# A change to a kernel

A Trainium2 kernel in raw Bass. Each change is traced through the code before it is run; then its result is given, and at the end why.

## The inputs

From the reference program:

~~~python
D_MODEL = 1024
BATCH = 1
SEQ = 512
DEPTH = 2
N_MIXERS = 2
N_SSM_LAYERS = (DEPTH + 1) // 2
N_ATTN_LAYERS = DEPTH // 2
SSM_EXPAND = 2
D_INNER = SSM_EXPAND * D_MODEL
SSM_HEAD_DIM = 64
SSM_HEADS = D_INNER // SSM_HEAD_DIM
SSM_GROUPS = 8
SSM_STATE = 128
SSM_CONV = 4
SSM_CHUNK = 128
SSM_CONV_DIM = D_INNER + 2 * SSM_GROUPS * SSM_STATE
SSM_IN_DIM = 2 * D_INNER + 2 * SSM_GROUPS * SSM_STATE + SSM_HEADS
ATTN_HEAD_DIM = 64
ATTN_HEADS = D_MODEL // (2 * ATTN_HEAD_DIM)
ATTN_V_DIM = 2 * ATTN_HEAD_DIM
Q_BLOCK = 128
D_FF = 2816
FFN_CONV = 3
RMS_EPS = 1e-6
kernel_name = "hybrid_ssd_diffattn_convffn"
_drawn_inputs = setup_inputs
def setup_inputs(seed: int = 0) -> dict:
    key = jax.random.key(seed)
    ks = jax.random.split(key, 24)
    f32 = jnp.float32
    def nrm(k, shape, scale):
        return jax.random.normal(k, shape, f32) * scale
    NS, NA = N_SSM_LAYERS, N_ATTN_LAYERS
    dt0 = jnp.exp(jax.random.uniform(ks[4], (NS, SSM_HEADS), f32, math.log(1e-3), math.log(1e-1)))
    return {
        "x": nrm(ks[0], (BATCH, SEQ, D_MODEL), 1.0),
        "ssm_w_in": nrm(ks[1], (NS, D_MODEL, SSM_IN_DIM), D_MODEL ** -0.5),
        "ssm_conv_w": nrm(ks[2], (NS, SSM_CONV, SSM_CONV_DIM), SSM_CONV ** -0.5),
        "ssm_conv_b": nrm(ks[3], (NS, SSM_CONV_DIM), 0.02),
        "ssm_dt_bias": dt0 + jnp.log(-jnp.expm1(-dt0)),
        "ssm_A_log": jnp.log(jax.random.uniform(ks[5], (NS, SSM_HEADS), f32, 1.0, 16.0)),
        "ssm_D": 1.0 + nrm(ks[6], (NS, SSM_HEADS), 0.1),
        "ssm_norm_g": 1.0 + nrm(ks[7], (NS, D_INNER), 0.1),
        "ssm_w_out": nrm(ks[8], (NS, D_INNER, D_MODEL), D_INNER ** -0.5),
        "attn_w_qkv": nrm(ks[9], (NA, D_MODEL, 3 * D_MODEL), D_MODEL ** -0.5),
        "attn_lambda_q1": nrm(ks[10], (NA, ATTN_HEAD_DIM), 0.1),
        "attn_lambda_k1": nrm(ks[11], (NA, ATTN_HEAD_DIM), 0.1),
        "attn_lambda_q2": nrm(ks[12], (NA, ATTN_HEAD_DIM), 0.1),
        "attn_lambda_k2": nrm(ks[13], (NA, ATTN_HEAD_DIM), 0.1),
        "attn_subln_g": 1.0 + nrm(ks[14], (NA, ATTN_V_DIM), 0.1),
        "attn_w_out": nrm(ks[15], (NA, D_MODEL, D_MODEL), D_MODEL ** -0.5),
        "norm_mix_pre": 1.0 + nrm(ks[16], (DEPTH, D_MODEL), 0.1),
        "norm_mix_post": 1.0 + nrm(ks[17], (DEPTH, D_MODEL), 0.1),
        "norm_ffn_pre": 1.0 + nrm(ks[18], (DEPTH, D_MODEL), 0.1),
        "norm_ffn_post": 1.0 + nrm(ks[19], (DEPTH, D_MODEL), 0.1),
        "ffn_w_up": nrm(ks[20], (DEPTH, D_MODEL, 2 * D_FF), D_MODEL ** -0.5),
        "ffn_conv_w": nrm(ks[21], (DEPTH, FFN_CONV, 2 * D_FF), FFN_CONV ** -0.5),
        "ffn_conv_b": nrm(ks[22], (DEPTH, 2 * D_FF), 0.02),
        "ffn_w_down": nrm(ks[23], (DEPTH, D_FF, D_MODEL), D_FF ** -0.5),
    }
def setup_inputs(seed=0):
    import zlib
    import numpy as np
    out = dict(_drawn_inputs(seed))
    spreads = {}
    factors = {}
    for name, (base, spread) in spreads.items():
        noise = np.random.default_rng([zlib.crc32(name.encode()), seed]).standard_normal(out[name].shape)
        drawn = base * np.exp(spread * noise) if base else spread * noise
        out[name] = __import__('jax').numpy.asarray(drawn.astype(out[name].dtype))
    for name, factor in factors.items():
        out[name] = (out[name] * factor).astype(out[name].dtype)
    return out
~~~

## The kernel

This version passes the check below. Parts that the changes do not touch are left out, as marked.

~~~python
import math
from contextlib import ExitStack, contextmanager
import numpy as np
import concourse.bass as bass
from concourse import mybir
F32 = mybir.dt.float32
F32R = mybir.dt.float32r
ALU = mybir.AluOpType
ACT = mybir.ActivationFunctionType
AX = mybir.AxisListType
P = 128
S = 512
NB = S // P
D = 1024
KC = D // P
# ... lines 16 to 19 left out
SSM_T, FFN_T = 4, 3
# ... lines 21 to 30 left out
SSMW = 4 * (SSM_T + 1) + 4
# ... lines 32 to 39 left out
        self.units, self.chunks, self.width, self.kind, self.prev = units, chunks, width, kind, prev
        self.U0 = prev.U0 + prev.units if prev else 0
        self.Q0 = prev.Q0 + prev.chunks if prev else 0
        self.before = {"in": 0, "out": 0}
# ... lines 44 to 46 left out
def phases():
    made, prev = [], None
    for units, chunks, width, kind in (
            (1 + 6 * NG, 1 + 6 * NG, KC * P, "in"), (2 * KC, KC, KC * P, "out"),
            (2 * FC, 2 * FC, KC * P, "in"), (2 * KC, KC, UW, "out"),
            (3 * NH, 3 * NH, KC * P, "in"), (KC, KC, KC * P, "out"),
            (2 * FC, 2 * FC, KC * P, "in"), (2 * KC, KC, UW, "out")):
# ... lines 54 to 56 left out
class Chain:
    def __init__(self, sem):
        self.sem, self.n, self.dyn = sem, 0, 0
    def __call__(self, ins):
        ins.then_inc(self.sem, 1)
# ... lines 62 to 66 left out
        first = self.n
# ... lines 68 to 72 left out
def trunk(nc, x_in, w_mix, w_sout, w_up0, w_dn0, w_qkv, w_aout, w_up1, w_dn1, params, lam_in, out):
    ctx = ExitStack()
    with ctx:
        MIX, SOUT, UP0, DN0, QKV, AOUT, UP1, DN1 = PH = phases()
        dram_of = dict(zip(PH, (w_mix, w_sout, w_up0, w_dn0, w_qkv, w_aout, w_up1, w_dn1)))
        def sb(name, shape, dt=F32, scope=ctx):
            return scope.enter_context(nc.sbuf_tensor(name, shape, dt))
        def sem(name):
# ... lines 81 to 86 stand in the diff
        lam_v = sb("lam_v", [P, 4 * DH])
        lam_p = sb("lam_p", [P, 2 * DH])
        lam_s = sb("lam_s", [P, 8])
        gsub = sb("gsub", [P, 1])
        slopes = sb("slopes", [P, NH])
        eps = sb("eps", [P, 1])
        ident = sb("ident", [P, P])
        ones = sb("ones", [P, P])
        mean_col = sb("mean_col", [P, 3])
# ... lines 96 to 99 left out
        diag_hi, diag_lo = sb("diag_hi", [P, NB, P], F32R), sb("diag_lo", [P, NB, P], F32R)
        ones_r = sb("ones_r", [P, P], F32R)
        r_pre = sb("r_pre", [P, S])
        ssq = sb("ssq", [P, S])
        sq = sb("sq", [P, 2, S])
        hn_lo = sb("hn_lo", [P, KC, S], F32R)
# ... lines 106 to 111 stand in the diff
            y_lo = sb("y_lo", [P, YC, S], F32R, scope=ssm)
            with ExitStack() as lap:
                acs_bc = sb("acs_bc", [P, HG, S], scope=lap)
                sb("early_hi", [P, HG, S], scope=lap)
                xc = sb("xc", [P, 2, S], scope=lap)
                bT = sb("bT", [P, S], scope=lap)
                cT = sb("cT", [P, S], scope=lap)
                ug_s = sb("ug_s", [P, SSM_T - 1 + S], scope=lap)
                cv_s = sb("cv_s", [P, S], scope=lap)
                btok = sb("btok", [P, NB, P], scope=lap)
                xdd = sb("xdd", [P, NB, HG, HD], scope=lap)
            y_hi = sb("y_hi", [P, YC, S], F32R, scope=ssm)
            sb("gap", [P, 1024], scope=ssm)
            with ExitStack() as lap:
                d_v = sb("d_v", [HS, S], scope=lap)
                d_e = sb("d_e", [HS, S], scope=lap)
                d_z = sb("d_z", [HS, S], scope=lap)
# ... lines 129 to 132 left out
                last_row = sb("last_row", [P, P], scope=lap)
# ... lines 134 to 143 left out
            nacs = sb("nacs", [P, NB, HS], scope=ssm)
            acs_tok = sb("acs_tok", [P, NB, HS], scope=ssm)
            wdec = sb("wdec", [P, NB, HS], scope=ssm)
            acs_g = sb("acs_g", [P, NB, HG], scope=ssm)
            ecs_bc = sb("ecs_bc", [P, HG, S], scope=ssm)
        with ExitStack() as ffn:
# ... lines 150 to 155 stand in the diff
            hb = sb("hb", [P, S], scope=ffn)
            fx_hi, fx_lo = sb("fx_hi", [P, 2, KC * P], F32R, scope=ffn), sb("fx_lo", [P, 2, KC * P], F32R, scope=ffn)
        with ExitStack() as att:
            o_hi = sb("o_hi", [P, NH, S], F32R, scope=att)
            o_lo = sb("o_lo", [P, NH, S], F32R, scope=att)
            qT = sb("qT", [P, 2, S], scope=att)
            kT = sb("kT", [P, 2, S], scope=att)
            vT = sb("vT", [P, 2, S], scope=att)
            vtok = sb("vtok", [P, 2, NB, P], scope=att)
            dist_i = sb("dist_i", [P, S], mybir.dt.int32, scope=att)
            dist = sb("dist", [P, S], scope=att)
            sc = sb("sc", [P, 2, 2, S], scope=att)
            pr = sb("pr", [P, 2, 2, S], scope=att)
            at = sb("at", [P, NB, S], scope=att)
            aT = sb("aT", [P, NB, S], scope=att)
            ob = sb("ob", [P, S], scope=att)
            osq = sb("osq", [P, S], scope=att)
            on = sb("on", [P, S], scope=att)
# ... lines 174 to 179 stand in the diff
        b_x = ctx.enter_context(nc.psum_tensor("b_x", [P, 2, S], F32))
        b_cb = ctx.enter_context(nc.psum_tensor("b_cb", [P, S], F32))
        b_y = ctx.enter_context(nc.psum_tensor("b_y", [P, 2, S], F32))
        scores_in = (b_x, b_y)
# ... lines 184 to 197 stand in the diff
        scaled, x_new, x_new_pool = sem("scaled"), sem("x_new"), sem("x_new_pool")
        hnhi_ready, hnlo_ready = sem("hnhi_ready"), sem("hnlo_ready")
        conv_ready = sem("conv_ready")
        dtv_ready, dtv_back, dt_ready, dt_back = (
            sem("dtv_ready"), sem("dtv_back"), sem("dt_ready"), sem("dt_back"))
        dt_in, dt_exp, al_exp, acs_ready, ecs_ready = (
            sem("dt_in"), sem("dt_exp"), sem("al_exp"), sem("acs_ready"), sem("ecs_ready"))
        dtr_ready, tok_ready, tot_ready, dec_in, dec_exp = (
            sem("dtr_ready"), sem("tok_ready"), sem("tot_ready"), sem("dec_in"), sem("dec_exp"))
        silu_ready = sem("silu_ready")
        trb_ready, trx_ready, cb_ready, st_ready, y_ready = (
            sem("trb_ready"), sem("trx_ready"), sem("cb_ready"), sem("st_ready"), sem("y_ready"))
        btok_ready, skip_ready, col_ready, seg_ready, seg_exp = (
            sem("btok_ready"), sem("skip_ready"), sem("col_ready"), sem("seg_ready"), sem("seg_exp"))
        xw_ready, cbm_ready, prev_ready, m_ready, cs_ready = (
            sem("xw_ready"), sem("cbm_ready"), sem("prev_ready"), sem("m_ready"), sem("cs_ready"))
        y_gated, ysq_ready, ysq_added, y_normed = (
            sem("y_gated"), sem("ysq_ready"), sem("ysq_added"), sem("y_normed"))
        yhi_ready, ylo_ready = sem("yhi_ready"), sem("ylo_ready")
        table_in = sem("table_in")
        gate_ready, hb_ready, hhi_ready, hlo_ready = (
            sem("gate_ready"), sem("hb_ready"), sem("hhi_ready"), sem("hlo_ready"))
        s_ready, s_taken, mx_ready, p_ready, a_ready, tr_ready, tr_copied = (
            sem("s_ready"), sem("s_taken"), sem("mx_ready"), sem("p_ready"),
            sem("a_ready"), sem("tr_ready"), sem("tr_copied"))
        pv_ready, ob_ready, on_ready, ohi_ready, olo_ready = (
            sem("pv_ready"), sem("ob_ready"), sem("on_ready"), sem("ohi_ready"), sem("olo_ready"))
        lam_dots, lam_exps, dist_made = sem("lam_dots"), sem("lam_exps"), sem("dist_made")
        ch = Chain(dve_done)
        N_CONST = 19
        MIX_CHAIN = 4 * (SSM_T - 1) + 10
        ATT_CHAIN = 2 * (4 * 3 + 4)
        order = ["pre0", "group"] + ["post1", "pre1", "post2", "pre2", "head"] + ["post3", "pre3", "post4"]
        norm_no, n = {}, 0
        for name in order:
# ... lines 233 to 238 stand in the diff
        def col(c):
            return par[:, bass.ds(c, 1)]
        WIDE = (UP0, QKV, UP1)
        def slot_of(ph, j):
            return (ph.U0 + j) % 2
        def halves_of(ph, j, first=False):
# ... lines 245 to 250 stand in the diff
            return w_hi[:, slot, 0:ph.width], w_lo[:, slot, 0:ph.width]
        def acc_of(ph, j):
            return bank[(ph.Q0 + j) % 2]
        def first_acc(ph, j):
            return (b_x if j >= 2 else b_y)[:, j % 2, :] if ph in WIDE else acc_of(ph, j)
        def aout_acc(j):
            return b_x[:, j - 2, :] if j in (2, 3) else acc_of(AOUT, j)
        def up_acc(ph, j, first=False):
# ... lines 259 to 265 stand in the diff
            sp.dma_start(raw[:, slot, 0:ph.width], dram_of[ph][j]).then_inc(raw_in[slot], 16)
# ... lines 267 to 284 stand in the diff
            pool.wait_ge(hi_made, ph.U0 + j + 1)
            nc.gpsimd.tensor_tensor(lo, raw[:, slot_of(ph, rep), 0:ph.width], hi.bitcast(F32),
# ... lines 287 to 295 stand in the diff
                k = PH.index(ph) + 1
                if k < len(PH):
                    split(eng, PH[k], j - ph.units, j - ph.units)
            else:
                split(eng, ph, j, j if rep is None else rep)
        def wait_bank(pe, ph, j):
# ... lines 302 to 304 left out
            elif ph is QKV and isinstance(j, int) and j in (4, 5):
                pe.wait_ge(evac["out"], pv.before["out"] + pv.chunks - 5 + j)
            elif isinstance(j, int) and j < 2:
                if pv is not None:
# ... lines 309 to 317 left out
        def product(acc, slot, c, hi, lo, first, last, weights=None):
# ... lines 319 to 323 left out
        def in_unit(pe, ph, j, rep):
            pe.wait_ge(lo_made, ph.U0 + j + 1)
            if ph in (UP0, UP1):
                wait_up_bank(pe, ph, j)
                acc = up_acc(ph, rep)
            else:
                wait_bank(pe, ph, j)
                acc = acc_of(ph, rep)
# ... lines 332 to 335 left out
        def norm_stat(squares, mean):
# ... lines 337 to 339 left out
            last.then_inc(stat_ready, 1)
        def norm_root(act, n):
            act.wait_ge(stat_ready, n + 1)
            nc.scalar.activation(root[:], b_norm[:, 0:NB], ACT.Sqrt, bias=eps[:]).then_inc(root_ready, 1)
        def norm_diag(dve, n, split=False):
            def on_diagonal(dst, r):
                return nc.vector.tensor_tensor(dst[:], ident[:].unsqueeze(1).to_broadcast([P, NB, P]),
                                               r.unsqueeze(2).to_broadcast([P, NB, P]), ALU.mult)
            dve.wait_ge(root_ready, n + 1)
            if not (isinstance(n, int) and n < 1):
                dve.wait_ge(diag_ready, n)
                dve.wait_ge(bc_ready, n)
            if not split:
                nc.vector.reciprocal(rcol[:], root[:]).then_inc(diag_ready, 1)
                return
            ch(nc.vector.reciprocal(rcol[:], root[:]))
            dve.wait_ge(dve_done, ch.value())
            ch(nc.vector.tensor_copy(rcol_hi[:], rcol[:]))
            dve.wait_ge(dve_done, ch.value())
            ch(nc.vector.tensor_tensor(rcol_lo[:], rcol[:], rcol_hi[:].bitcast(F32), ALU.subtract))
            ch(on_diagonal(diag_hi, rcol_hi[:].bitcast(F32)))
            dve.wait_ge(dve_done, ch.value())
            on_diagonal(diag_lo, rcol_lo[:].bitcast(F32)).then_inc(diag_ready, 1)
        def norm_bcast(pe, n, split=False):
# ... lines 364 to 376 left out
        def square(act, n, m, rep, src):
            if isinstance(m, int) and m < 2:
                if n and m == 0:
                    act.wait_ge(sq_added, (KC - 1) * n)
                elif n:
                    act.wait_ge(stat_ready, norm_before(n) + 1)
            else:
                act.wait_ge(sq_added, (KC - 1) * n + m - 1)
            return nc.scalar.activation(sq[:, rep % 2, :], src, ACT.Square)
        def add_square(pool, name, m, rep):
            n = sum_no[name]
            if isinstance(m, int) and m == KC - 1:
                return
            if isinstance(m, int) and m == 0:
                if n:
                    pool.wait_ge(stat_ready, norm_before(n) + 1)
            else:
                pool.wait_ge(sq_added, (KC - 1) * n + m)
            pool.wait_ge(sq_ready, KC * n + m + 1)
            if isinstance(m, int) and m == 0:
                nc.gpsimd.tensor_copy(ssq[:], sq[:, 0, :]).then_inc(sq_added, 1)
            else:
# ... lines 399 to 410 stand in the diff
        GAINS = {0: (None, (0, 0)), 1: ((0, 1), (0, 2)), 2: ((0, 3), (1, 0)), 3: ((1, 1), (1, 2)), 4: ((1, 3), None)}
        POOL_ADDS = {b: () for b in range(1, 4)}
        POOL_ADDS[4] = (1, 3, 5, 6)
        def wait_x(eng, b, m):
            by_pool = m in POOL_ADDS[b]
            n = sum(len(POOL_ADDS[k]) if by_pool else KC - len(POOL_ADDS[k]) for k in range(1, b))
            n += sum((k in POOL_ADDS[b]) == by_pool for k in range(m + 1))
# ... lines 418 to 428 stand in the diff
                wide_start(pe, b, nxt)
                return
            for j in range(2):
                pe.wait_ge(lo_made, nxt.U0 + j + 1)
            for c in range(KC):
                if c == KC - 1:
                    sum_stat(pe, f"pre{b}")
                pe.wait_ge(hnlo_ready, KC * b + c + 1)
                for j in range(2):
                    last = product(acc_of(nxt, j), slot_of(nxt, j), c, hn_hi[:, c, :], hn_lo[:, c, :],
# ... lines 439 to 441 left out
            norm_bcast(pe, norm_no[f"pre{b}"])
        def wide_start(pe, b, nxt):
            def chunk(j, c):
                return product(first_acc(nxt, j), 0, c, hn_hi[:, c, :], hn_lo[:, c, :], c == 0, c == KC - 1,
                               halves_of(nxt, j, True))
            pe.wait_ge(hnhi_ready, KC * b + 1)
            for j in range(4):
                pe.wait_ge(lo_made, nxt.U0 + j + 1)
                wh, wl = halves_of(nxt, j, True)
                nc.tensor.matmul(first_acc(nxt, j), wh[:, 0:P], hn_hi[:, 0, :], start=True, stop=False)
                nc.tensor.matmul(first_acc(nxt, j), wl[:, 0:P], hn_hi[:, 0, :], start=False, stop=False)
            pe.wait_ge(hnlo_ready, KC * b + 1)
            for j in range(4):
                nc.tensor.matmul(first_acc(nxt, j), halves_of(nxt, j, True)[0][:, 0:P], hn_lo[:, 0, :],
                                 start=False, stop=False)
            for c in range(1, KC - 2):
                pe.wait_ge(hnlo_ready, KC * b + c + 1)
                for j in range(4):
                    chunk(j, c)
            for n, j in enumerate((2, 3, 0, 1)):
                for c in (KC - 2, KC - 1):
# ... lines 463 to 478 stand in the diff
                if b:
                    wait_x(act, b, m)
                else:
# ... lines 482 to 488 stand in the diff
            else:
                norm_root(act, norm_no[f"pre{b}"])
                split_hi(act, nxt, 2, 2)
            act.wait_ge(bc_ready, norm_no[f"pre{b}"] + 1)
            nc.scalar.activation(r_pre[:], b_norm[:], ACT.Copy).then_inc(rpre_copied, 1)
        def boundary_pool(pool, b, nxt=None):
            def add(m):
                pool.wait_ge(scaled, sum(len(POOL_ADDS[k]) for k in range(1, b)) + POOL_ADDS[b].index(m) + 1)
                nc.gpsimd.tensor_tensor(x[:, m, :], x[:, m, :], mbuf[:, m, :], ALU.add).then_inc(x_new_pool, 1)
# ... lines 498 to 504 stand in the diff
        def boundary_dve(dve, b, nxt=None):
            def lo(m):
                dve.wait_ge(hnhi_ready, KC * b + m + 1)
                nc.vector.scalar_tensor_tensor(hn_lo[:, m, :], x[:, m, :], gain(*GAINS[b][1], m),
                                               hn_hi[:, m, :].bitcast(F32), ALU.mult, ALU.subtract
# ... lines 510 to 517 stand in the diff
                                                     b_norm[:], ALU.mult, ALU.mult)
                if m in POOL_ADDS[b]:
                    ins.then_inc(scaled, 1)
                else:
                    ch(ins)
                    made[m] = ch.value()
            made = {}
            if b:
                scale(0)
            for m in range(KC):
                if b and 1 < m and m + 1 < KC:
                    scale(m + 1)
                if b and m not in POOL_ADDS[b]:
                    dve.wait_ge(dve_done, made[m])
                    nc.vector.tensor_tensor(x[:, m, :], x[:, m, :], mbuf[:, m, :], ALU.add).then_inc(x_new, 1)
                if b and m == 0:
                    scale(1)
                if m and GAINS[b][1] is not None:
                    lo(m - 1)
                if b and m == 1:
                    scale(2)
            if GAINS[b][1] is not None:
                lo(KC - 1)
                if b:
                    split_lo_dve(dve, nxt, 4)
                norm_diag(dve, norm_no[f"pre{b}"])
                if not b:
                    split_lo_dve(dve, nxt, 2)
                dve.wait_ge(rpre_copied, b + 1)
        def out_halves_pe(pe, ph, i, hi, lo, tiles, ready=None, mid=None):
            for q in range(4):
                half, s = divmod(q, 2)
                pe.wait_ge(lo_made, ph.U0 + 4 * i + q + 1)
# ... lines 551 to 563 left out
        def sout_start(pe):
            def part(u, ks):
                m = u % 4
                for k in ks:
                    pe.wait_ge(ylo_ready, Y_ORDER.index(k) + 1)
# ... lines 569 to 571 left out
            def begin(u):
                pe.wait_ge(lo_made, SOUT.U0 + u + 1)
# ... lines 574 to 595 left out
            norm_bcast(pe, norm_no["group"] + NG - 1, split=True)
# ... lines 597 to 601 left out
                part(u, range(KC, YC)).then_inc(unit_done, 1)
        def out_chunk_act(act, ph, m, rep, b, units_before):
            act.wait_ge(unit_done, ph.U0 + units_before)
            if ph is SOUT and isinstance(m, int) and m < 4:
                acc = sout_acc(m)
            elif ph is AOUT and isinstance(m, int) and m < 4:
# ... lines 608 to 614 stand in the diff
                ahead(split, eng, ph, 4 * i + 2, 2)
            ahead(split, eng, ph, 4 * i + 3, 3)
# ... lines 617 to 625 stand in the diff
                chunk(2 * i + 1, 1, 4 * i + 4)
        def out_wholes(eng, ph, i, split, chunk, last=False):
# ... lines 628 to 636 stand in the diff
                chunk(2 * i + 1, 1, 2 * i + 2)
        def out_phase(eng, ph, body, split, chunk):
            n = KC // 2
            if ph is SOUT:
                for m in range(4):
                    ahead(split, eng, SOUT, 6 + m, m % 2)
                    chunk(m, m % 2, 5 + m)
                body(eng, ph, 2, split, chunk)
            elif ph is AOUT:
                ahead(split, eng, AOUT, 4, 4)
                chunk(0, 0, 1)
                ahead(split, eng, AOUT, 5, 5)
                for m in range(1, 4):
                    chunk(m, m % 2, m + 1)
                body(eng, ph, 2, split, chunk)
            else:
                body(eng, ph, 0, split, chunk)
                with eng.Fori(1, n - 1) as i:
                    body(eng, ph, i, split, chunk)
            body(eng, ph, n - 1, split, chunk, True)
        def out_phase_act(act, ph, body, b, nxt=None):
            nc.scalar.activation(spare[:], eps[:], ACT.Sqrt).then_inc(table_in, 1)
            act.wait_ge(table_in, b)
            out_phase(act, ph, body, split_hi, lambda m, rep, u: out_chunk_act(act, ph, m, rep, b, u))
            boundary_act(act, b, nxt)
        def out_phase_pool(pool, ph, body, b, nxt=None):
            def no_split(eng, ph, j, rep):
                return
            out_phase(pool, ph, body, no_split, lambda m, rep, u: add_square(pool, f"post{b}", m, rep))
            boundary_pool(pool, b, nxt)
        def out_phase_dve(dve, ph, b, nxt=None, first=2):
            dve.wait_ge(lo_made, ph.U0 + first)
            if first % 2:
                split_lo_dve(dve, ph, first)
            with dve.Fori((first + 1) // 2, ph.units // 2) as i:
# ... lines 672 to 678 stand in the diff
            dve.wait_ge(unit_done, ph.U0 + j + (3 if first and j < 2 else 1))
            if not (isinstance(n_conv, int) and n_conv == 0):
                dve.wait_ge(conv_ready, n_conv)
            acc = up_acc(ph, rep, first) if ph in (UP0, UP1) else acc_of(ph, rep)[:]
            nc.vector.tensor_tensor(ug[:, taps - 1:taps - 1 + S], acc[:], r_pre[:],
                                    ALU.mult).then_inc(evac["in"], 1)
            dve.wait_ge(evac["in"], ph.before["in"] + j + 1)
            ch(nc.vector.tensor_scalar(dst, ug[:, taps - 1:taps - 1 + S], col(wcol + taps - 1), col(wcol + taps),
                                       ALU.mult, ALU.add))
            if mid is not None:
                mid()
            for t in range(taps - 1):
                dve.wait_ge(dve_done, ch.value())
                ins = nc.vector.scalar_tensor_tensor(dst, ug[:, t:t + S], col(wcol + t), dst, ALU.mult, ALU.add)
# ... lines 693 to 717 left out
        def turn_pe(pe, g, first=False):
# ... lines 719 to 739 left out
        def mix_pe(pe, g, first=False):
# ... lines 741 to 777 left out
        def segments(act, g, first=False):
# ... lines 779 to 787 left out
        def squares_act(act, g):
            for jj in range(2):
                act.wait_ge(y_gated, 2 * g - 1 + jj)
                nc.scalar.activation(yt[:, jj, :], y_at(2 * g - 2 + jj), ACT.Square).then_inc(ysq_ready, 1)
        def take_btok(act, g, first=False):
# ... lines 793 to 796 left out
        def mix_act(act, g, first=False, last=False):
# ... lines 798 to 837 left out
            for jj in range(2):
                nc.scalar.activation(yt[:, jj, :], xc[:, jj, :], ACT.Copy,
                                     scale=col(SSM0 + SSMW * g + 4 * (SSM_T + 1) + jj)).then_inc(skip_ready, 1)
# ... lines 841 to 849 left out
            nc.scalar.activation(m_t[:], m_t[:], ACT.Exp, scale=-1.0).then_inc(seg_exp, 1)
# ... lines 851 to 855 left out
        def add_y_squares(pool, g):
            pool.wait_ge(ysq_ready, 2 * g)
            nc.gpsimd.tensor_tensor(yt[:, 0, :], yt[:, 0, :], yt[:, 1, :], ALU.add).then_inc(ysq_added, 1)
        def mix_pool(pool, g, first=False):
# ... lines 860 to 874 left out
        def y_gate_dve(dve, g):
# ... lines 876 to 880 left out
            for jj in range(2):
                dve.wait_ge(dve_done, ch.value() - 1 + jj)
                nc.vector.tensor_tensor(y_at(2 * g - 2 + jj), yt[:, jj, :], zs[:, jj, :], ALU.mult).then_inc(y_gated, 1)
        def y_norm_dve(dve, g):
            dve.wait_ge(bc_ready, norm_no["group"] + g)
# ... lines 886 to 892 left out
        def dt_dve(dve):
            def step(ins):
                ch(ins)
                dve.wait_ge(dve_done, ch.value())
# ... lines 897 to 909 left out
            nc.vector.scalar_tensor_tensor(dt_tok[:].rearrange("p c h -> p (c h)"), t_p[:], 2.0, t_v[:],
                                           ALU.mult, ALU.add).then_inc(dt_ready, 1)
        def acs_dve(dve):
# ... lines 913 to 915 left out
            dve.wait_ge(dve_done, ch.value())
# ... lines 917 to 920 left out
        def prev_dve(dve, g):
# ... lines 922 to 926 left out
            for c in range(1, NB - 1):
                dve.wait_ge(dve_done, ch.value())
# ... lines 929 to 931 left out
                dve.wait_ge(dve_done, ch.value())
# ... lines 933 to 941 left out
        def mix_dve(dve, g, first=False, last=False):
# ... lines 943 to 957 left out
            if first:
# ... lines 959 to 961 left out
                nc.vector.tensor_copy(acs_tok[:].rearrange("p c h -> p (c h)"),
                                      b_cb[:, 0:NB * HS]).then_inc(tok_ready, 1)
                dve.wait_ge(tok_ready, 1)
                nc.vector.tensor_copy(acs_g[:], acs_tok[:, :, 0:HG]).then_inc(col_ready, 1)
                dve.wait_ge(dve_done, ch.value())
# ... lines 967 to 972 left out
            nc.vector.tensor_tensor(zs[:, 0, :], acc_of(MIX, 5)[:], r_pre[:], ALU.mult).then_inc(evac["in"], 1)
            if first:
                dve.wait_ge(tot_ready, 1)
                nc.vector.tensor_tensor(wdec[:].rearrange("p c h -> p (c h)"), b_cb[:, 0:NB * HS],
                                        nacs[:].rearrange("p c h -> p (c h)"), ALU.add).then_inc(dec_in, 1)
            ahead(split_lo_dve, dve, MIX, 7 + 6 * g, 7)
            if first:
                dve.wait_ge(dec_exp, 1)
                ch(nc.vector.tensor_tensor(wdec[:], wdec[:], dt_tok[:], ALU.mult))
                dve.wait_ge(dve_done, ch.value())
# ... lines 983 to 985 left out
            nc.vector.tensor_tensor(zs[:, 1, :], acc_of(MIX, 6)[:], r_pre[:], ALU.mult).then_inc(evac["in"], 1)
# ... lines 987 to 1013 left out
        def y_split_dve(dve, ks):
            for k in ks:
                dve.wait_ge(yhi_ready, Y_ORDER.index(k) + 1)
# ... lines 1017 to 1052 left out
        def ffn_pool(pool, dn):
            pool.wait_ge(lo_made, dn.U0 + 2)
        def ffn_dve(dve, up, layer):
# ... lines 1056 to 1060 left out
            def pair(m, rep, gate=None, up_half=None, first=False):
                def lo(j, r):
                    return None if j is None else lambda: ahead(split_lo_dve, dve, up, j, j if isinstance(j, int) else r)
# ... lines 1064 to 1082 left out
            dve.wait_ge(dve_done, ch.value())
# ... lines 1084 to 1095 left out
        def aout_step(pe, j, c):
            if c == 0:
                pe.wait_ge(lo_made, AOUT.U0 + j + 1)
# ... lines 1099 to 1107 left out
        def att_pe(pe, h, b):
# ... lines 1109 to 1146 left out
            if one:
                pe.wait_ge(evac["in"], QKV.before["in"] + 3 * h + (1 if starting else 0))
# ... lines 1149 to 1186 left out
        def att_act(act, h, b):
# ... lines 1188 to 1230 left out
            if two:
                act.wait_ge(pv_ready, h - 1)
                nc.scalar.activation(ob[:], b_pv[:], ACT.Copy)
                nc.scalar.activation(osq[:], b_pv[:], ACT.Square).then_inc(ob_ready, 1)
# ... lines 1235 to 1246 left out
        def att_dve(dve, h, b):
# ... lines 1248 to 1251 left out
            def take(j, dst):
                u = 3 * h + j
                first = isinstance(u, int) and u < 4
                dve.wait_ge(unit_done, QKV.U0 + u + (3 if first and u < 2 else 1))
                acc = first_acc(QKV, u) if first else acc_of(QKV, rep + j)
# ... lines 1257 to 1262 left out
            def biased(i):
# ... lines 1264 to 1267 left out
                nc.vector.scalar_tensor_tensor(
                    sc[:, sl, :, 0:keys], dist[:, S - keys:S].unsqueeze(1).to_broadcast([P, 2, keys]),
                    slopes[:, bass.ds(h - 1, 1)], scores_in[sl][:, :, 0:keys], ALU.mult, ALU.add).then_inc(s_taken, 1)
# ... lines 1271 to 1273 left out
            def combine(i):
# ... lines 1275 to 1281 left out
                dve.wait_ge(dve_done, ch.value())
                ch(nc.vector.tensor_scalar(cf[:, sl, 1:2], cf[:, sl, 1:2], lam_s[:, 4:5], None, ALU.mult))
                ch(nc.vector.tensor_scalar(at[:, i, 0:keys], pr[:, sl, 0, 0:keys], cf[:, sl, 0:1], None, ALU.mult))
                dve.wait_ge(dve_done, ch.value())
                nc.vector.scalar_tensor_tensor(at[:, i, 0:keys], pr[:, sl, 1, 0:keys], cf[:, sl, 1:2],
                                               at[:, i, 0:keys], ALU.mult, ALU.add).then_inc(a_ready, 1)
            if proj:
                take(0, qT)
            if isinstance(h, int) and h == 1:
# ... lines 1291 to 1293 left out
                dve.wait_ge(dve_done, ch.value())
                ch(nc.vector.tensor_scalar(lam_s[:, 4:5], lam_s[:, 4:5], -LAMBDA_INIT, None, ALU.add))
                dve.wait_ge(dve_done, ch.value())
# ... lines 1297 to 1312 left out
            if two:
                dve.wait_ge(bc_ready, norm_no["head"] + h - 1)
# ... lines 1315 to 1323 left out
        def att_rounds(eng, part, chained=None, plain=2):
# ... lines 1325 to 1338 left out
        def _(sp):
            load_unit(sp, MIX, 0, 0)
            sp.dma_start(par[:], params).then_inc(par_in, 16)
            load_unit(sp, MIX, 1, 1)
            for m in range(KC):
                sp.dma_start(x[:, m, :], x_in[:, m, :]).then_inc(x_in_s[m], 16)
            sp.dma_start(lam_v[:], lam_in.partition_broadcast(P)).then_inc(lam_in_s, 16)
            def group(g, first=False):
                for c in range(6):
                    if c == 4 and first:
                        load_unit(sp, MIX, 1 + c, 1 + c)
                        sp.wait_ge(acs_ready, 1)
                        sp.dma_start(scratch[0], d_acs[:]).then_inc(acs_out, 16)
                        sp.wait_ge(ecs_ready, 1)
                        sp.dma_start(scratch[1], d_z[:]).then_inc(ecs_out, 16)
                    if c == 5 and first:
                        load_unit(sp, MIX, 1 + c, 1 + c)
                        sp.wait_ge(acs_out, 16)
                        sp.dma_start(acs_bc[:], scratch[0, 0:HG, :].partition_broadcast(P)).then_inc(acs_in, 16)
                        sp.wait_ge(ecs_out, 16)
                        sp.dma_start(ecs_bc[:], scratch[1, 0:HG, :].partition_broadcast(P)).then_inc(ecs_in, 16)
                    if c == 5 and not first:
                        sp.wait_ge(prev_ready, g)
                        sp.wait_ge(cs_ready, g)
                        rows = scratch[1, bass.ds(HG * g, HG), :]
                        sp.dma_start(ecs_bc[:], rows.partition_broadcast(P)).then_inc(ecs_in, 16)
                    if not (first and c in (0, 4, 5)):
                        load_unit(sp, MIX, 1 + 6 * g + c, 1 + c)
                    if c == 1 and not first:
                        sp.wait_ge(seg_ready, g)
                        rows = scratch[0, bass.ds(HG * g, HG), :]
                        sp.dma_start(acs_bc[:], rows.partition_broadcast(P)).then_inc(acs_in, 16)
            group(0, True)
# ... lines 1372 to 1378 stand in the diff
                wait_x(sp, 4, m)
                sp.dma_start(out[:, m, :], x[:, m, :]).then_inc(y_sent, 16)
            sp.wait_ge(y_sent, 16 * KC)
        @block.gpsimd
        def _(pool):
# ... lines 1384 to 1388 left out
            def picked(tile, base, step, cmp, fill, width=P):
                pool.wait_ge(consts, n)
                const(nc.gpsimd.affine_select(out=tile, in_=tile, compare_op=cmp, fill=fill, base=base,
                                              pattern=[[step, width]], channel_multiplier=1))
# ... lines 1393 to 1434 left out
        def _(act):
# ... lines 1436 to 1467 left out
        def _(dve):
# ... lines 1469 to 1478 left out
            nc.vector.tensor_scalar(d_v[:], d_v[:], par[0:HS, DTB:DTB + 1], None, ALU.add).then_inc(dtv_ready, 1)
# ... lines 1480 to 1499 left out
            dve.wait_ge(dve_done, ch.value())
            nc.vector.tensor_reduce(lam_s[:, 0:2], lam_p[:].rearrange("p (a d) -> p a d", a=2), AX.X,
                                    ALU.add).then_inc(lam_dots, 1)
# ... lines 1503 to 1509 left out
        def _(pe):
# ... lines 1511 to 1524 left out
            for j in (4, 5):
                pe.wait_ge(lo_made, AOUT.U0 + j + 1)
# ... lines 1527 to 1531 left out
            with pe.Fori(3, KC // 2) as i:
                for s in range(2):
                    pe.wait_ge(lo_made, AOUT.U0 + 2 * i + s + 1)
# ... lines 1535 to 1542 left out
def _tiles(w, cols, k0=0, k1=None):
# ... lines 1544 to 1619 left out
~~~

## The check

Each version is built for the chip and then run in the instruction-level simulator with its race detector on. The run must end, and the outputs must be finite and agree with the reference within bounds. A version can fail by a data race, a semaphore race, a deadlock, NaN or inf, wrong values, a read of memory that it has not written, or a refusal by the build. The simulator fills memory that was never written with NaN and refuses most reads of bytes that still belong to an earlier tile.

## Change 1, to the kernel above

~~~diff
--- before.py
+++ after.py
@@ -81,6 +81,7 @@
             return ctx.enter_context(nc.semaphore(name))
         x = sb("x", [P, KC, S])
         raw = sb("raw", [P, 2, UW])
+        raw3 = sb("raw3", [P, KC * P])
         w_hi = sb("w_hi", [P, 2, UW], F32R)
         w_lo = sb("w_lo", [P, 2, UW], F32R)
         par = sb("par", [P, NPAR])
@@ -106,6 +107,8 @@
         with ExitStack() as lap:
             mbuf = sb("mbuf", [P, KC, S], scope=lap)
         hn_hi = sb("hn_hi", [P, KC, S], F32R)
+        with ExitStack() as lap:
+            sq_all = sb("sq_all", [P, KC, S], scope=lap)
         with ExitStack() as ssm:
             with ExitStack() as lap:
                 ybuf = sb("ybuf", [P, YC, S], scope=lap)
@@ -150,6 +153,8 @@
             h_hi = sb("h_hi", [P, FC, S], F32R, scope=ffn)
             h_lo = sb("h_lo", [P, FC, S], F32R, scope=ffn)
             ug_f = sb("ug_f", [P, FFN_T - 1 + S], scope=ffn)
+            with ExitStack() as lap:
+                fw_hi, fw_lo = sb("fw_hi", [P, KC * P], F32R, scope=lap), sb("fw_lo", [P, KC * P], F32R, scope=lap)
             cg = sb("cg", [P, S], scope=ffn)
             cu = sb("cu", [P, S], scope=ffn)
             sg = sb("sg", [P, S], scope=ffn)
@@ -174,6 +179,7 @@
             nmx = sb("nmx", [P, 2, 2], scope=att)
             den = sb("den", [P, 2, 2], scope=att)
             cf = sb("cf", [P, 2, 2], scope=att)
+            aw_hi, aw_lo = sb("aw_hi", [P, KC * P], F32R, scope=att), sb("aw_lo", [P, KC * P], F32R, scope=att)
             ax_hi, ax_lo = sb("ax_hi", [P, 2, KC * P], F32R, scope=att), sb("ax_lo", [P, 2, KC * P], F32R, scope=att)
         bank = [ctx.enter_context(nc.psum_tensor(f"bank{i}", [P, S], F32)) for i in range(2)]
         b_norm = ctx.enter_context(nc.psum_tensor("b_norm", [P, S], F32))
@@ -184,14 +190,14 @@
         b_tr, b_pv = b_cb, b_norm
         scratch = nc.dram_tensor("scratch", [2, HS, S], F32).ap()
         par_in, lam_in_s, x_in_s = sem("par_in"), sem("lam_in_s"), [sem(f"x_in{m}") for m in range(KC)]
-        raw_in = [sem("raw_in0"), sem("raw_in1")]
+        raw_in, raw3_in = [sem("raw_in0"), sem("raw_in1")], sem("raw3_in")
         acs_out, ecs_out, acs_in, ecs_in = sem("acs_out"), sem("ecs_out"), sem("acs_in"), sem("ecs_in")
         y_sent = sem("y_sent")
         hi_made, lo_made, unit_done = sem("hi_made"), sem("lo_made"), sem("unit_done")
         evac = {"in": sem("evac_in"), "out": sem("evac_out")}
         dve_done = sem("dve_done")
         consts = sem("consts")
-        sq_ready, sq_added = sem("sq_ready"), sem("sq_added")
+        sq_ready, sq_added, sq_half = sem("sq_ready"), sem("sq_added"), sem("sq_half")
         stat_ready, root_ready, diag_ready, bc_ready = (
             sem("stat_ready"), sem("root_ready"), sem("diag_ready"), sem("bc_ready"))
         rpre_copied = sem("rpre_copied")
@@ -233,6 +239,8 @@
             norm_no[name] = n
             n += {"group": NG, "head": NH}.get(name, 1)
         sum_no = {name: n for n, name in enumerate(x for x in order if x not in ("group", "head"))}
+        sums_whole = [f"pre{b}" for b in range(1, 4)]
+        norms_post = [f"post{b}" for b in range(1, 5)]
         def gain(layer, kind, m):
             c = NORM0 + (layer * 4 + kind) * KC + m
             return par[:, c:c + 1]
@@ -245,6 +253,8 @@
             if first and ph in WIDE and j < 2:
                 hi, lo = (ax_hi, ax_lo) if ph is QKV else (fx_hi, fx_lo)
                 return hi[:, j, 0:ph.width], lo[:, j, 0:ph.width]
+            if first and ph in WIDE and j == 3:
+                return (aw_hi[:], aw_lo[:]) if ph is QKV else (fw_hi[:], fw_lo[:])
             if first and ph is AOUT and j in (2, 3):
                 return ax_hi[:, j - 2, 0:ph.width], ax_lo[:, j - 2, 0:ph.width]
             slot = slot_of(ph, j)
@@ -259,7 +269,20 @@
             if first:
                 return first_acc(ph, j)
             return b_x[:, j % 2, :] if j % 4 >= 2 else acc_of(ph, j)
+        def raw_of(ph, j, first=False):
+            return raw3[:] if first and ph in WIDE and j == 3 else raw[:, slot_of(ph, j), 0:ph.width]
+        def raw_landed(eng, ph, j, rep, first=False):
+            slot = slot_of(ph, rep)
+            if first and ph in WIDE and j == 3:
+                eng.wait_ge(raw3_in, 16 * (WIDE.index(ph) + 1))
+                return
+            apart = [w for w in WIDE if slot_of(w, 3) == slot and w.U0 <= ph.U0 and not (w is ph and first and j < 3)]
+            eng.wait_ge(raw_in[slot], 8 * (ph.U0 + j) + (16 - 8 * slot) - 16 * len(apart))
         def load_unit(sp, ph, j, rep):
+            if ph in WIDE and isinstance(j, int) and j == 3:
+                sp.wait_ge(lo_made, ph.U0)
+                sp.dma_start(raw3[:], dram_of[ph][j]).then_inc(raw3_in, 16)
+                return
             slot = slot_of(ph, rep)
             if not (isinstance(j, int) and ph.U0 + j < 2):
                 sp.wait_ge(lo_made, ph.U0 + j - 1)
@@ -267,18 +290,18 @@
         def split_hi(act, ph, j, rep):
             slot, U = slot_of(ph, rep), ph.U0 + j
             first = (ph in WIDE or ph is AOUT) and isinstance(j, int)
-            act.wait_ge(raw_in[slot], 8 * U + (16 - 8 * slot))
+            raw_landed(act, ph, j, rep, isinstance(j, int))
             if ph is AOUT and first and j in (2, 3):
                 act.wait_ge(unit_done, QKV.U0 + 4)
             elif ph is AOUT and first and j in (4, 5):
                 act.wait_ge(unit_done, U - 3)
-            elif first and ph in WIDE and j < 2:
+            elif first and ph in WIDE and j in (0, 1, 3):
                 act.wait_ge(unit_done, ph.U0 - 2)
-            elif ph in WIDE and first and j in (2, 3, 4, 5):
+            elif ph in WIDE and first and j in (2, 4, 5):
                 act.wait_ge(unit_done, U - 3)
             elif not (isinstance(j, int) and U < 2):
                 act.wait_ge(unit_done, U - 1)
-            nc.scalar.activation(halves_of(ph, rep, first and j < 4)[0], raw[:, slot, 0:ph.width],
+            nc.scalar.activation(halves_of(ph, rep, first and j < 4)[0], raw_of(ph, rep, first and j < 4),
                                  ACT.Copy).then_inc(hi_made, 1)
         def split_lo(pool, ph, j, rep):
             hi, lo = halves_of(ph, rep, ph is AOUT and isinstance(j, int))
@@ -287,9 +310,10 @@
                                     ALU.subtract).then_inc(lo_made, 1)
         def split_lo_dve(dve, ph, j, rep=None):
             rep = j if rep is None else rep
-            hi, lo = halves_of(ph, rep, isinstance(j, int) and j < 2)
+            first = ph in WIDE and isinstance(j, int) and j < 4
+            hi, lo = halves_of(ph, rep, first)
             dve.wait_ge(hi_made, ph.U0 + j + 1)
-            nc.vector.tensor_tensor(lo, raw[:, slot_of(ph, rep), 0:ph.width], hi.bitcast(F32),
+            nc.vector.tensor_tensor(lo, raw_of(ph, rep, first), hi.bitcast(F32),
                                     ALU.subtract).then_inc(lo_made, 1)
         def ahead(split, eng, ph, j, rep=None):
             if isinstance(j, int) and j >= ph.units:
@@ -399,12 +423,20 @@
                 nc.gpsimd.tensor_tensor(ssq[:], ssq[:], sq[:, rep % 2, :], ALU.add).then_inc(sq_added, 1)
         def sum_stat(pe, name):
             n = sum_no[name]
+            post = name in norms_post
             pe.wait_ge(sq_added, (KC - 1) * (n + 1))
+            whole = name in sums_whole
             for b in range(NB):
-                nc.tensor.matmul(b_norm[:, b:b + 1], ssq[:, b * P:(b + 1) * P], mean_col[:, 0:1],
-                                 start=b == 0, stop=False)
-            pe.wait_ge(sq_ready, KC * (n + 1))
+                last = nc.tensor.matmul(b_norm[:, b:b + 1], ssq[:, b * P:(b + 1) * P], mean_col[:, 0:1],
+                                        start=b == 0, stop=whole and b == NB - 1)
+            if whole:
+                last.then_inc(stat_ready, 1)
+                return
             for b in range(NB):
+                if post and b == 0:
+                    pe.wait_ge(sq_half, norms_post.index(name) + 1)
+                if b == (NB // 2 if post else 0):
+                    pe.wait_ge(sq_ready, KC * (n + 1))
                 last = nc.tensor.matmul(b_norm[:, b:b + 1], sq[:, (KC - 1) % 2, b * P:(b + 1) * P],
                                         mean_col[:, 0:1], start=False, stop=b == NB - 1)
             last.then_inc(stat_ready, 1)
@@ -418,11 +450,18 @@
             eng.wait_ge(x_new_pool if by_pool else x_new, n)
         def wait_x_scaled(eng, b):
             wait_x(eng, b, KC - 1)
+        def unread(pe, n):
+            for _ in range(n):
+                nc.tensor.matmul(b_cb[:], ones_r[:], diag_hi[:].rearrange("p b t -> p (b t)"), start=True, stop=True)
         def boundary_pe(pe, b, nxt=None):
             if b:
                 pe.wait_ge(rpre_copied, b)
                 sum_stat(pe, f"post{b}")
+                if nxt is not None:
+                    unread(pe, 3)
                 norm_bcast(pe, norm_no[f"post{b}"])
+                if nxt is not None:
+                    unread(pe, 6)
             if nxt is None:
                 return
             if nxt in WIDE:
@@ -463,16 +502,13 @@
                     pe.wait_ge(hnlo_ready, KC * b + c + 1)
                     last = chunk(j, c)
                 last.then_inc(unit_done, 1)
-                if n == 0:
-                    wait_x_scaled(pe, b)
+                if n == 1:
                     sum_stat(pe, f"pre{b}")
                 elif n == 2:
                     norm_bcast(pe, norm_no[f"pre{b}"])
         def boundary_act(act, b, nxt=None):
             if b:
                 norm_root(act, norm_no[f"post{b}"])
-                if nxt is not None:
-                    split_hi(act, nxt, 3, 3)
             if GAINS[b][1] is None:
                 return
             for m in range(KC):
@@ -482,7 +518,10 @@
                     act.wait_ge(x_in_s[m], 16)
                 nc.scalar.activation(hn_hi[:, m, :], x[:, m, :], ACT.Copy,
                                      scale=gain(*GAINS[b][1], m)).then_inc(hnhi_ready, 1)
-                square(act, sum_no[f"pre{b}"], m, m, x[:, m, :]).then_inc(sq_ready, 1)
+                if b:
+                    nc.scalar.activation(sq_all[:, m, :], x[:, m, :], ACT.Square).then_inc(sq_ready, 1)
+                else:
+                    square(act, sum_no[f"pre{b}"], m, m, x[:, m, :]).then_inc(sq_ready, 1)
             if b:
                 split_hi(act, nxt, 4, 4)
                 norm_root(act, norm_no[f"pre{b}"])
@@ -498,7 +537,7 @@
             for m in range(KC):
                 if b and m in POOL_ADDS[b]:
                     add(m)
-                if nxt is not None and m:
+                if nxt is MIX and m:
                     add_square(pool, f"pre{b}", m - 1, m - 1)
             if nxt is not None:
                 pool.wait_ge(lo_made, nxt.U0 + (5 if nxt in WIDE else 3))
@@ -510,8 +549,6 @@
                                                ).then_inc(hnlo_ready, 1)
             if b:
                 norm_diag(dve, norm_no[f"post{b}"])
-                if nxt is not None:
-                    split_lo_dve(dve, nxt, 3)
                 dve.wait_ge(bc_ready, norm_no[f"post{b}"] + 1)
             def scale(m):
                 ins = nc.vector.scalar_tensor_tensor(mbuf[:, m, :], mbuf[:, m, :], gain(*GAINS[b][0], m),
@@ -608,7 +645,13 @@
                 acc = aout_acc(m)
             else:
                 acc = acc_of(ph, rep)
-            square(act, sum_no[f"post{b}"], m, rep, acc[:]).then_inc(sq_ready, 1)
+            if isinstance(m, int) and m == KC - 1:
+                act.wait_ge(sq_added, (KC - 1) * sum_no[f"post{b}"] + m - 1)
+                for half, done in ((0, sq_half), (1, sq_ready)):
+                    cols = slice(half * S // 2, (half + 1) * S // 2)
+                    nc.scalar.activation(sq[:, rep % 2, cols], acc[:, cols], ACT.Square).then_inc(done, 1)
+            else:
+                square(act, sum_no[f"post{b}"], m, rep, acc[:]).then_inc(sq_ready, 1)
             nc.scalar.activation(mbuf[:, m, :], acc[:], ACT.Copy).then_inc(evac["out"], 1)
         def out_halves(eng, ph, i, split, chunk, last=False):
             if not (ph in (DN0, DN1) and isinstance(i, int) and i == 0):
@@ -617,9 +660,10 @@
             ahead(split, eng, ph, 4 * i + 4, 4)
             if last:
                 ahead(split, eng, ph, 4 * i + 5, 5)
-                ahead(split, eng, ph, 4 * i + 6, 6)
             chunk(2 * i, 0, 4 * i + 3)
             if last:
+                ahead(split, eng, ph, 4 * i + 6, 6)
+                ahead(split, eng, ph, 4 * i + 7, 7)
                 chunk(2 * i + 1, 1, 4 * i + 4)
             else:
                 ahead(split, eng, ph, 4 * i + 5, 5)
@@ -628,9 +672,10 @@
             ahead(split, eng, ph, 2 * i + 2, 2)
             if last:
                 ahead(split, eng, ph, 2 * i + 3, 3)
-                ahead(split, eng, ph, 2 * i + 4, 4)
             chunk(2 * i, 0, 2 * i + 1)
             if last:
+                ahead(split, eng, ph, 2 * i + 4, 4)
+                ahead(split, eng, ph, 2 * i + 5, 5)
                 chunk(2 * i + 1, 1, 2 * i + 2)
             else:
                 ahead(split, eng, ph, 2 * i + 3, 3)
@@ -672,7 +717,7 @@
                 split_lo_dve(dve, ph, 2 * i, 0)
                 split_lo_dve(dve, ph, 2 * i + 1, 1)
             if nxt is not None:
-                for j in range(3):
+                for j in range(4):
                     split_lo_dve(dve, nxt, j)
             boundary_dve(dve, b, nxt)
         def conv(dve, ph, j, rep, ug, taps, wcol, dst, n_conv, mid=None, first=False):
@@ -1372,7 +1417,9 @@
             with sp.Fori(1, NG) as g:
                 group(g)
             for ph in PH[1:]:
-                with sp.Fori(0, ph.units // 2) as i:
+                for j in range(4 if ph in WIDE else 0):
+                    load_unit(sp, ph, j, j)
+                with sp.Fori(2 if ph in WIDE else 0, ph.units // 2) as i:
                     load_unit(sp, ph, 2 * i, 0)
                     load_unit(sp, ph, 2 * i + 1, 1)
             for m in range(KC):
~~~

### Trace

1. The hunks, in order.
- `raw3` [P, 1024] F32 is added. `sq_all` [P, KC, S] sits in a scope closed at once, so it shares bytes with the start of the ssm, ffn and att regions.
- `fw_hi/fw_lo` sit in a closed scope before `cg`; `aw_hi/aw_lo` are in att.
- Semaphores `raw3_in` and `sq_half`; lists `sums_whole` (pre1..pre3) and `norms_post`.
- `halves_of`, `raw_of`, `raw_landed`, `load_unit`, `split_hi` and `split_lo_dve` give unit 3 of a WIDE phase its own raw and weight buffers.
- `sum_stat`: pre1..pre3 use only `ssq`; post sums wait on `sq_half` first.
- `unread`: extra matmuls into `b_cb`.
- `wide_start` moves its sum to n == 1 and drops `wait_x_scaled`.
- `boundary_act` squares into `sq_all` when b > 0 and drops its split of unit 3.
- `boundary_pool` calls `add_square` only for `nxt is MIX`.
- `boundary_dve` drops its split of unit 3.
- The last chunk's square is in halves; the last `ahead` calls move; DVE splits four units; SP loads four WIDE units statically.

2. Raw loads. UP0.U0 = 49 + 16 = 65. Unit 3 is U = 68, parity 0, and loads to `raw3` after `lo_made` 65. Unit 0 is U = 65, slot 1: the wait is 8*65 + 8 = 528 = 33 loads, which are the odd units 1..65. Unit 1 is U = 66, slot 0: 8*66 + 16 = 544 = 34 loads, the evens 0..66. Unit 5 is U = 70, slot 0: `apart` holds UP0, so 560 + 16 - 16 = 560 = 35, the evens 0..70 less unit 68. MIX and SOUT subtract nothing, as UP0.U0 exceeds theirs. The first WIDE phase counts correctly.

3. Does the moved splitting block itself? In SOUT's last body i = 3, ACT does `ahead` 16 and 17, chunk(6) which waits 15 units, then `ahead` 18 and 19 (UP0 units 2 and 3), then chunk(7). Unit 2 waits `unit_done` 64, and PE reaches that without UP0's halves. Unit 3 waits 63 and `raw3_in` 16. SP gives that load after `lo_made` 65. DVE runs `for j in range(4)` in the same order as ACT, so `hi_made` and `lo_made` agree. No cycle shows here.

4. Do the `fw` bytes collide? `fw_hi` takes 4096 B over `cg` and `cu`; `fw_lo` takes 4096 B over `sg` and `hb`; `fx` begins right after those 8192 B. The first UP0 conv waits `unit_done` U0 + 3, and PE's order is 2, 3, 0, 1, so unit 3 has been multiplied before `cg` is written. `aw` has bytes of its own in att. Growth of the ffn case is only `raw3`, 4096 B; att also gains 8192 B. NPAR and several tensors are left out, so an exact space sum cannot be formed.

5. The post sum. For post1 (sum number 1), ACT at m = 7 waits `sq_added` 13, which Pool reaches after adding m = 5. Half 0 increments `sq_half` to 1, half 1 increments `sq_ready` to 16. PE reads column blocks 0 and 1 after `sq_half` and 2 and 3 after `sq_ready` 16. `sq_added` 14 comes from Pool's seven adds. This sum completes.

6. `unread` writes `b_cb` from `ones_r` and `diag_hi`, both F32R in SBUF, 512 fp32 columns, one bank. `diag_hi` was written by the split group norm, and the non-split post norm does not rewrite it. At boundary 1 the call follows `sq_ready` 16, after all eight chunks were squared; an earlier chunk's copy precedes on ACT's queue, and its later squares order it. Where `sout_acc` lives is left out; any of its banks would have been evacuated by then. No conflict is found on the printed lines.

7. Who consumes `sq_all`, and who fills `ssq` for pre1? ACT writes `sq_all[:, m, :]` and increments `sq_ready`. The whole of `boundary_act`, `boundary_pool`, `boundary_dve` and `wide_start` is visible between diff and listing. None reads `sq_all`. The name is new, so no unaltered left-out line can read it either.

8. Then does `sum_stat(pe, "pre1")` still get its semaphore? Its number is 2, so it keeps `pe.wait_ge(sq_added, (KC - 1) * (n + 1))` = 21. After post1 the count is 14. Formerly `boundary_pool` called `add_square` for m - 1 = 0..6, seven increments, giving 21. Now `if nxt is MIX and m:` is false for nxt = UP0. `add(m)` increments `x_new_pool`, and POOL_ADDS[1] is empty anyway. The DVE adds increment `x_new`. Nothing takes over the seven increments. A left-out unaltered line cannot hide them: the passing program's count was already filled by the removed calls, and later waits are offset from 7 per sum.

9. Could Pool run ahead and supply them from post2? Pool passes `lo_made` U0 + 5 and goes towards DN0. `add_square("post2", 0)` has n = 3 and first waits `stat_ready, norm_before(n) + 1`, the statistic of pre1, which PE issues only after the 21. Its `sq_ready` 25 also needs ACT's DN0 chunk 0. Neither arrives.

10. The state at the stop. PE finishes units 2 and 3 of UP0 (n = 0 and 1) and waits `sq_added` >= 21. ACT has made all eight squares, passed `split_hi` of unit 4 (`unit_done` 66 is met), and `norm_root` waits the pre1 `stat_ready`. DVE finishes `split_lo_dve(…, 4)` and waits `root_ready` in `norm_diag`. Pool waits as in step 9. SP waits on `lo_made` for further loads. All are held on one missing addition.

11. Before that point, is there a race? `sq_all` covers the first 16384 B of the ssm region (`ybuf`/`y_lo`). ACT writes it after `wait_x`, which follows post1's statistic on PE and so all SOUT reads of `y_lo`. Dropping `wait_x_scaled` is followed by the `sq_added` wait that never passes, so nothing runs on it.

12. Weighing. The missing seven `sq_added` increments at boundary 1 are certain on every schedule. A space refusal would come earlier but nothing printed shows one, and no earlier race was found. The forecast is a hang with PE waiting for `sq_added` 21 while it holds 14. The writes to `sq_all` with no reader look like an unfinished move of the squares' sum, not a timing probe.

Verdict before the run: it deadlocks (chance of passing: 3 in 100).

### Result

The version deadlocked.

~~~text
DeadlockException: Deadlock detected!
simulate(): machine quiescent with 42 timeline(s) still parked — deadlock:
  core 0 I-1121: parked on SemWait { wait: SyncWait { sync_type: semaphore, id: 128, ant_name: Some("stat_ready"), wait_mode: sem_ge_imm, wait_value: Some(11), wait_reg: None }, receive_overhead_ns: 8 }
  core 0 I-2803: parked on SemWait { wait: SyncWait { sync_type: semaphore, id: 129, ant_name: Some("root_ready"), wait_mode: sem_ge_imm, wait_value: Some(11), wait_reg: None }, receive_overhead_ns: 11 }
  core 0 I-487: parked on SemWait { wait: SyncWait { sync_type: semaphore, id: 119, ant_name: Some("lo_made"), wait_mode: sem_ge_imm, wait_value: Some(111), wait_reg: None }, receive_overhead_ns: 8 }
  core 0 I-5263: parked on SemWait { wait: SyncWait { sync_type: semaphore, id: 126, ant_name: Some("sq_added"), wait_mode: sem_ge_imm, wait_value: Some(21), wait_reg: None }, receive_overhead_ns: 29 }
[cut]
~~~

## Trying a fix

Step 8 found it: PE's I-5263 waits `sq_added` 21, held at 14. ACT's `stat_ready` 11 and DVE's `root_ready` 11 follow. `lo_made` 111 is DN0.U0 + 2, `ffn_pool`'s wait, before step 9's stop. Pool must sum all eight `sq_all` chunks for pre1..pre3 in seven additions.

~~~diff
--- before.py
+++ after.py
@@ -540,4 +540,13 @@
                 if nxt is MIX and m:
                     add_square(pool, f"pre{b}", m - 1, m - 1)
+                elif nxt is not None and m:
+                    n = sum_no[f"pre{b}"]
+                    if m == 1:
+                        pool.wait_ge(stat_ready, norm_no[f"post{b}"] + 1)
+                    else:
+                        pool.wait_ge(sq_added, (KC - 1) * n + m - 1)
+                    pool.wait_ge(sq_ready, KC * n + m + 1)
+                    nc.gpsimd.tensor_tensor(ssq[:], sq_all[:, 0, :] if m == 1 else ssq[:], sq_all[:, m, :],
+                                            ALU.add).then_inc(sq_added, 1)
             if nxt is not None:
                 pool.wait_ge(lo_made, nxt.U0 + (5 if nxt in WIDE else 3))
~~~

Chunks 0 and 1 are added first, then six more, so `sq_added` gains seven and `ssq` holds eight squares. The wait on the post statistic protects `ssq`. The last addition follows ACT's wait for x chunk 7, hence every DVE read of `b_norm`, which replaces `wait_x_scaled`. No space is added. The first stop hid the later boundaries, `raw3` counts and reused weight bytes; these recount cleanly where printed, but left-out lines keep some risk. Chance of passing: 85 in 100.

The patched version passed the check.

The pass bears out the seven missing additions as the fault and shows that the later boundaries complete; the patched version was not run on a chip. It cures: `ssq` now gets all eight squares. It adds no order beyond `ssq`'s reuse and each square's arrival, and gives up no part of the change. "Pool must sum" is too strong: `boundary_dve` could, with the same waits.

## Why change 1 failed

The rule is in the code: a threshold kept in `sum_stat` needs increments that some engine still issues. Before the change the `add_square` calls in `boundary_pool` issued them for every boundary with a next phase, and their additions also put the squares in `ssq`. A chip would hang too, since the Trainium skill's page on debugging hangs counts unsatisfiable semaphore waits among kernel hangs; this was not run.

The trace in hindsight. The forecast was right, and step 8 decided it. Two side claims of step 10 are false. Its "one missing addition" is seven, as step 8 counts them. The other is "Pool waits as in step 9". Step 9 puts Pool at `add_square("post2", 0)`, but `ffn_pool` stands before it with `pool.wait_ge(lo_made, dn.U0 + 2)`, while `lo_made` has reached only 70. The conclusion that Pool supplies nothing holds. Step 9 also used `norm_before`, whose body is left out, and step 6 left open where `sout_acc` lives. The failing run reported no race before its stop. The patched version passed, so the build's space, the `raw3` counts and the reused weight bytes also held through the later boundaries.

To carry over. When a sum moves to a new buffer or engine and its old increments are guarded off, count the increments still issued against every wait threshold kept, and check that the new buffer has a reader.
